# A change to a kernel

A Trainium2 kernel in Tile. Each change is traced through the code before it is run; then its result is given, and at the end why.

## The inputs

From the reference program:

~~~python
D_MODEL = 1024
BATCH = 1
SEQ = 1024
DEPTH = 2
GRID_W = 64
CTX_LEN = 256
EPS = 1e-6
NEG_INF = -1e30
MIX_WIDTH = D_MODEL
A_GROUPS = 4
A_CHUNK = 128
A_WIDTH = MIX_WIDTH // 2
A_GDIM = A_WIDTH // A_GROUPS
B_HEADS = 8
B_WIDTH = MIX_WIDTH - A_WIDTH
B_HDIM = B_WIDTH // B_HEADS
NA_ROWS = 8
NA_COLS = 16
NA_QCB = NA_COLS
NA_KCB = 2 * NA_COLS
C_HEADS = 16
C_KV_HEADS = 4
C_HDIM = D_MODEL // C_HEADS
C_QBLOCK = 128
ROPE_THETA = 10000.0
D_FF = 2816
CONV_W = 3
N_EVEN = (DEPTH + 1) // 2
N_ODD = DEPTH // 2
IN_AB = 2 * A_WIDTH + 3 * B_WIDTH
IN_C = (C_HEADS + 2 * C_KV_HEADS) * C_HDIM
kernel_name = "hybrid_gmlp_natten_gqa_convffn_dit"
_drawn_inputs = setup_inputs
def setup_inputs(seed: int = 0) -> dict:
    key = jax.random.key(seed)
    ks = jax.random.split(key, 24)
    nrm = lambda k, shape, s: jax.random.normal(k, shape, jnp.float32) * s
    return {
        "x": nrm(ks[0], (BATCH, SEQ, D_MODEL), 1.0),
        "c": nrm(ks[1], (BATCH, D_MODEL), 1.0),
        "ctx": nrm(ks[2], (BATCH, CTX_LEN, D_MODEL), 1.0),
        "c_ctx": nrm(ks[3], (D_MODEL,), 1.0),
        "w_ada": nrm(ks[4], (DEPTH, D_MODEL, 6 * D_MODEL), 0.5 * D_MODEL ** -0.5),
        "b_ada": nrm(ks[5], (DEPTH, 6 * D_MODEL), 0.02),
        "norm_g": 1.0 + nrm(ks[6], (DEPTH, 4, D_MODEL), 0.05),
        "w_in_ab": nrm(ks[7], (N_EVEN, D_MODEL, IN_AB), D_MODEL ** -0.5),
        "a_w_s": nrm(ks[8], (N_EVEN, A_GROUPS, A_CHUNK, A_CHUNK), A_CHUNK ** -0.5),
        "a_b_s": 1.0 + nrm(ks[9], (N_EVEN, A_GROUPS, A_CHUNK), 0.1),
        "a_v_g": 1.0 + nrm(ks[10], (N_EVEN, A_WIDTH), 0.05),
        "b_rpb": nrm(ks[11], (N_EVEN, B_HEADS, 2 * NA_ROWS - 1, 2 * NA_COLS - 1), 0.5),
        "w_out_ab": nrm(ks[12], (N_EVEN, MIX_WIDTH, D_MODEL), MIX_WIDTH ** -0.5),
        "w_qkv_c": nrm(ks[13], (N_ODD, D_MODEL, IN_C), D_MODEL ** -0.5),
        "c_q_g": 1.0 + nrm(ks[14], (N_ODD, C_HDIM), 0.05),
        "c_k_g": 1.0 + nrm(ks[15], (N_ODD, C_HDIM), 0.05),
        "w_out_c": nrm(ks[16], (N_ODD, C_HEADS * C_HDIM, D_MODEL), (C_HEADS * C_HDIM) ** -0.5),
        "w_up": nrm(ks[17], (DEPTH, D_MODEL, 2 * D_FF), D_MODEL ** -0.5),
        "conv_w": nrm(ks[18], (DEPTH, CONV_W, 2 * D_FF), CONV_W ** -0.5),
        "conv_b": nrm(ks[19], (DEPTH, 2 * D_FF), 0.02),
        "w_down": nrm(ks[20], (DEPTH, D_FF, D_MODEL), D_FF ** -0.5),
    }
def setup_inputs(seed=0):
    import zlib
    import numpy as np
    out = dict(_drawn_inputs(seed))
    spreads = {}
    factors = {'a_b_s': 2.91, 'a_v_g': 5.235, 'b_rpb': 5.819, 'c_q_g': 8.0, 'c_k_g': 8.0, 'conv_b': 5.538}
    for name, (base, spread) in spreads.items():
        noise = np.random.default_rng([zlib.crc32(name.encode()), seed]).standard_normal(out[name].shape)
        drawn = base * np.exp(spread * noise) if base else spread * noise
        out[name] = __import__('jax').numpy.asarray(drawn.astype(out[name].dtype))
    for name, factor in factors.items():
        out[name] = (out[name] * factor).astype(out[name].dtype)
    return out
~~~

## The kernel

This version passes the check below. Parts that the changes do not touch are left out, as marked.

~~~python
import math
from contextlib import ExitStack, contextmanager
import numpy as np
import concourse.bass as bass
import concourse.tile as tile
from concourse import bass_utils, mybir
F32 = mybir.dt.float32
F32R = mybir.dt.float32r
AF = mybir.ActivationFunctionType
ALU = mybir.AluOpType
AX = mybir.AxisListType
PSUM = bass.MemoryType.PSUM
DRAM = bass.MemoryType.DRAM
P = 128
T = 1024
C = 256
S = T + C
NT = S // P
D = 1024
KD = D // P
# ... lines 21 to 23 left out
NH = DFF // P
HF = 512
# ... lines 26 to 40 left out
class Net:
# ... lines 42 to 48 left out
        self.sp = pool("sp", 4)
        self.dr = pool("dr", 1, space=DRAM)
    def t(self, pool, shape, tag, bufs=None, dt=F32):
        self.n += 1
        kw = {} if bufs is None else {"bufs": bufs}
        return pool.tile(list(shape), dt, tag=tag, name=f"{tag}_{self.n}", **kw)
    def bank(self):
        return self.t(self.b1, [P, 512], "b1")
# ... lines 57 to 67 left out
    def in_order(self, *engines):
        traced = self.nc.cur_bb.bb.instructions
        last = traced[-1]
        yield
        start = next(k for k in reversed(range(len(traced))) if traced[k] is last) + 1
        kinds, before = [e.engine for e in engines], {}
# ... lines 74 to 87 left out
    def split(self, hi, lo, src, hi_eng="s", lo_eng="v"):
        nc = self.nc
        if hi_eng == "s":
            nc.scalar.copy(hi, src)
        else:
            nc.vector.tensor_copy(hi, src)
        if lo_eng == "p":
            nc.gpsimd.tensor_tensor(lo, src, hi.bitcast(F32), op=ALU.subtract)
        else:
            nc.vector.tensor_tensor(lo, src, hi.bitcast(F32), op=ALU.subtract)
    def wload(self, src, shape):
        raw = self.t(self.wp, [P, 1024], "wraw", 3)
# ... lines 100 to 124 left out
        self.ident = c([P, P], "ident")
# ... lines 126 to 130 left out
        self.ones = c([P, 64], "ones")
# ... lines 132 to 153 left out
    def ada_units(self, pool, l, b, bufs, small, acc, turn):
        nc = self.nc
        raw = None
        for k in range(KD + 1):
# ... lines 158 to 162 left out
            if k < KD:
                raw = self.t(pool(), [P, 2048], "awr", bufs)
# ... lines 165 to 170 left out
        pt = turn()
# ... lines 172 to 182 left out
    def steps(self, g, n):
        for _ in range(n):
            next(g, None)
# ... lines 186 to 194 left out
    def gate_row(self, l, which, rows, small):
        nc = self.nc
        q0, off = 2 * which, (3 * which + 2) * D
        raw = self.t(self.dr, [2, D], f"gr{l}{which}")
# ... lines 199 to 233 left out
    def norm_apply(self, batch, xm, mod, ks=range(KD)):
        nc = self.nc
        A, B = mod
# ... lines 237 to 248 left out
    def norm_in(self, segs, xm, mod):
        for batch in self.norm_load(segs):
            self.norm_apply(batch, xm, mod)
# ... lines 252 to 276 left out
    def squares(self, src, ss):
        junk = self.t(self.bj, [P, HF], "bj") if self.junk is None else self.junk
# ... lines 279 to 295 left out
    def unit_rows(self, h, eng="s"):
        ss = self.t(self.sp, [P, 2], "ss2", 8)
# ... lines 298 to 300 left out
        if eng == "s":
# ... lines 302 to 304 left out
    def turned(self, hs, mod, s, put, then=None):
        A, B = mod
        for j0 in range(0, KD, 2):
            ps = self.t(self.bt, [P, 512], "b1")
            for j in (j0, j0 + 1):
                o = ps[:, (j - j0) * 256:(j - j0 + 1) * 256]
                for i, h in enumerate(hs):
                    self.nc.tensor.transpose(o[:, i * P:(i + 1) * P], h[:, j * P:(j + 1) * P], self.ident)
# ... lines 313 to 318 left out
    def split_in_place(self, hi, lo, eng="v"):
        nc = self.nc
        nc.vector.tensor_copy(hi, lo.bitcast(F32))
        (nc.gpsimd if eng == "p" else nc.vector).tensor_tensor(lo, lo.bitcast(F32), hi.bitcast(F32), op=ALU.subtract)
    def xm_turned(self, hs, mod, s, hi, lo):
        self.turned(hs, mod, s, lambda j: self.tmp(), lambda j, x: self.split(hi(j), lo(j), x, "v", "p" if self.junk is not None and j % 2 else "v"))
    def tmp(self):
        if self.junk is not None:
            return self.t(self.pp, [P, 256], "tq", 4)
        self.ntmp = (self.ntmp + 1) % 2
        if self.ntmp:
            self.tm = self.t(self.bm, [P, HF], "bm")
            return self.tm[:, :256]
        return self.tm[:, 256:]
# ... lines 333 to 339 stand in the diff
            self.split(xm[0][k][:, :n], xm[1][k][:, :n], raw[:, :n], "v", eng)
    def out_proj(self, ops, w, groups, gates, src, dst):
        nc = self.nc
        hf = 0
        for tiles in groups:
            ys = {}
            for last in range(2):
                ws = self.wcols(w, hf * HF, HF, KD)
                for t in tiles:
                    ps = self.t(self.by, [P, HF], "by")
                    self.gemm_tok(ps, ops(t), ws)
                    if not last:
                        y, ss = self.t(self.pp, [P, HF], "y", self.yb), self.t(self.sp, [P, 2], "ss2", 8)
                        nc.scalar.copy(y, ps)
# ... lines 354 to 359 left out
    def up_weights(self, l, j, ctx, pool, again=False):
# ... lines 361 to 367 left out
        def part(src):
            hi, lo = self.t(self.wp, [P, 1024], "whi", 4, F32R), self.t(self.wp, [P, 1024], "wlo", 4, F32R)
            n = src.shape[1]
            self.split(hi[:, :n], lo[:, :n], src)
            return [tuple(y[:, c:c + HF].rearrange("p (k n) -> p k n", k=4) for y in (hi, lo)) for c in range(0, n, HF)]
        def sums(i):
            A11, A12, A21, A22 = (r[:, c:c + HF] for r in (load(j), load(NH + j)) for c in (0, HF))
            if i == 1:
                box["s"] = self.t(pool(), [P, 1024], "sw", 1)
            s0, s1 = box["s"][:, :HF], box["s"][:, HF:]
            if i == 1:
                nc.gpsimd.tensor_tensor(s0, A21, A22, op=ALU.add)
                nc.gpsimd.tensor_tensor(s1, s0, A11, op=ALU.subtract)
            else:
                nc.gpsimd.tensor_tensor(s0, A11, A21, op=ALU.subtract)
                nc.gpsimd.tensor_tensor(s1, A12, s1, op=ALU.subtract)
            return part(box["s"])
        def first():
            r = part(load(j))
            if again:
                box.clear()
            return r
        return [first, lambda: sums(1), lambda: sums(2), lambda: part(load(NH + j) if ctx else load(NH + j)[:, HF:])]
    def ffn_up(self, l, ctx, pre, zb, pool, side=None):
        nc = self.nc
        V, G = nc.vector, nc.gpsimd
        add = lambda o, x, y, e=V: e.tensor_tensor(o, x, y, op=ALU.add)
# ... lines 395 to 397 left out
        steps = [self.up_weights(l, j, ctx, pool, 2 <= j < pre) for j in range(NH)]
        ready, state = {}, {}
        X, Xc = {}, []
        def ahead(n):
            while order and len(ready) < n:
                j, i = order.pop(0)
                ready[j, i] = steps[j][i]()
# ... lines 405 to 407 left out
        def product(W, v):
            hi, lo = X[v]
            o = self.t(self.by, [P, HF], "by")
# ... lines 411 to 415 left out
        def plain(Ws):
            o = self.t(self.by, [P, HF], "by")[:, :C]
# ... lines 418 to 431 left out
        def one(j):
# ... lines 433 to 435 left out
            nc.scalar.copy(za[:, HF:], p1)
# ... lines 437 to 451 left out
        def two(j, hook=None):
            za, oa, og, a, d = state.pop(j)
            C11, C12 = za[:, :HF], za[:, HF:]
            S1, S2 = take(j, 1)
            p6 = product(S2, "T2")
            add(C12, p6, C12)
            p5 = product(S1, "T1")
            if hook:
                hook()
            zg = zt()
            C21, C22 = zg[:, :HF], zg[:, HF:]
            nc.scalar.copy(C22, p5)
            S3, S4 = take(j, 2)
            p7 = product(S3, "T3")
            add(C21, p7, C12)
            add(C12, C12, C22, G)
            add(C22, C21, C22, G)
            p3 = product(S4, "B22")
            add(C12, p3, C12)
            if oa is None:
                oa = ot()
                if ctx:
                    conv(oa[:, T:], plain(a), j)
            conv(oa[:, :T], za, j)
            d = d or take(j, 3)
            p4 = product(d[0] if not ctx else d[1], "T4")
            V.tensor_tensor(C21, C21, p4, op=ALU.subtract)
            if og is None:
                og = ot()
                if ctx:
                    conv(og[:, T:], plain(d), NH + j)
            conv(og[:, :T], zg, NH + j)
            nc.scalar.activation(og, og, AF.Silu)
            self.last_gate = V.tensor_tensor(oa, oa, og, op=ALU.mult)
            (nc.scalar if j == NH - 1 and not ctx else nc.sync).dma_start(self.hidD[j], oa[:, :T])
            if ctx:
                c = max(i for i, x in enumerate(self.CUT[:-1]) if x <= j % (NH // 2))
                nc.sync.dma_start(self.hidC[c][j // (NH // 2)][:, :, j % (NH // 2) - self.CUT[c], :], oa[:, T:].rearrange("p (x n) -> p x n", x=2))
        def run(X_, Xc_, hook1, hook2):
# ... lines 491 to 494 left out
            for j in range(NH):
                if j >= pre:
                    one(j)
                if side:
                    self.steps(side, 1 if j % 4 else 2)
                if j == NH - 1:
                    hook1()
                two(j, hook2 if j == NH - 1 else None)
# ... lines 503 to 505 left out
    FORM = {1: ("a11", "b11", None), 2: ("a12", "b21", None), 5: ("a21", "t1", ("a21", "a22", 1)),
            6: ("a21", "t2", ("a21", "a11", 0)), 3: ("a12", "b22", ("a12", "a21", 0)),
            7: ("a11", "t3", ("a22", "a21", 0)), 4: ("a22", "t4", None)}
    def down_sums(self, l, pool):
        nc, w = self.nc, self.a["w_down"][l]
        self.tD[l] = [self.t(self.dr, [P, 2, D], f"tD{l}_{k}") for k in range(NH // 2)]
        sub = lambda o, x, y: nc.gpsimd.tensor_tensor(o, x, y, op=ALU.subtract)
        for k in range(NH // 2):
# ... lines 514 to 520 stand in the diff
            sub(v, v, y)
            yield
# ... lines 523 to 529 stand in the diff
        V, G = nc.vector, nc.gpsimd
        w = self.a["w_down"][l]
        pairs = [(t, t + 4) for t in range(4)] + ([(8, 9)] if ctx else [])
        chunks = [range(x, y) for x, y in zip(self.CUT, self.CUT[1:])]
        res = {}
        cnt = [0, 0, 0]
        def load_b(c, nm):
            f = int(nm[1]) - 1
            res[nm] = []
            for k in chunks[c]:
                x = A()
                if nm[0] == "t":
                    src = self.tD[l][k][:, f % 2, (1 - f // 2) * HF:(2 - f // 2) * HF]
# ... lines 543 to 550 left out
        def load_a(c, nm):
            r, h = int(nm[1]) - 1, int(nm[2]) - 1
            res[nm] = []
            for i, k in enumerate(chunks[c]):
                x = blocks(nm, i)
                nc.sync.dma_start(x, self.hidD[k + h * (NH // 2)][:, r * HF:(r + 1) * HF])
                res[nm].append(x)
            if ctx:
                n = len(chunks[c])
                x = blocks(nm, 4)[:, :n * P]
                nc.sync.dma_start(x.rearrange("p (k n) -> p k n", k=n), self.hidC[c][h][:, r])
                res[nm].append(x)
        def prep(c, nm):
# ... lines 564 to 571 left out
            def weight(i):
                x = self.t(self.wp, [P, 1024], "wlo" if cnt[0] % 2 else "whi", 4, F32R)
                cnt[0] += 1
                self.split(x[:, :HF], x[:, HF:], res[b][i])
                o[1][i] = x[:, :HF], x[:, HF:]
            def hidden(i):
                hi, lo = (x[:, :res[a][i].shape[1]] for x in units(cnt[1]))
                cnt[1] += 1
                self.split(hi, lo, res[a][i])
# ... lines 581 to 583 left out
            sums = [lambda i=i: summed(a, asum, i, G) for i in range(nu)]
            both = lambda f, g: lambda: (f(), g())
            early = [both(f, g) for f, g in zip(early + [lambda: None], sums)]
# ... lines 587 to 591 left out
            m = units.n - units.used
            units.used = nu
            return early + late[:m], late[m:]
        def multiply(o, c, nm, p, k0, k1):
            xs, ws = ops[c, nm]
            n = len(ws)
            for k in range(k0, k1):
# ... lines 599 to 603 left out
        def first():
            for n in range(4):
                weights(n)
        def second():
            load_a(0, "a11")
            for f in sum(prep(*items[0]), []):
                f()
        def run(src, dst, sink):
# ... lines 612 to 614 left out
            def result(r):
                for p in range(len(pairs)):
                    x = rows[r, p] = self.t(self.pp, [P, D], f"y{r}_{p}", 1)
                    for f in range(2):
                        Y[f"{r + 1}{f + 1}", p] = x[:, f * HF:(f + 1) * HF]
# ... lines 620 to 636 left out
            def collect(c, nm, p, o):
                y11, y12, y21, y22 = (Y[q, p] for q in ("11", "12", "21", "22"))
                last = c == len(chunks) - 1
# ... lines 640 to 702 left out
            for n, (c, nm) in enumerate(items):
                weights(n + 4)
                early, late = prep(*items[n + 1]) if n + 1 < len(items) else ([], [])
                last = c == len(chunks) - 1
                np_ = len(pairs)
# ... lines 708 to 739 left out
    def mlp(self, xa, opA, l, ctx, yT, w_out, src, mid, dst, ahead=None, after=None):
# ... lines 741 to 746 left out
        with ExitStack() as e0:
            pool = lambda name, e: e.enter_context(tc.tile_pool(name=f"{name}{l}", reuse_waits="tile", bufs=1))
            xb = pool("xb", e0)
            B = lambda i: self.t(xb, [P, HF], f"xb{i}", 1, F32R)
            with self.banks(out=4, turn=2):
              with self.banks(junk=1, tmp=1):
                with ExitStack() as e1:
                  xb2 = pool("xd", e1)
                  E = lambda dt=F32: self.t(xb2, [P, HF], "xd", 16, dt)
                  with ExitStack() as e2:
# ... lines 757 to 780 left out
                      if l == 0:
                          side = self.ada_queue(lambda: up[0], [(1, b) for b in range(3)], bufs=1, small=lambda tag, p, n: self.t(up[0], [p, n], tag, 1),
                                                acc=lambda: self.t(self.bj, [P, HF], "bj"), turn=lambda: self.t(self.bt, [P, 512], "b1"))
# ... lines 784 to 825 left out
                  blocks = lambda nm, i: self.t(*((xb, [P, HF], f"xb{at[nm] + i}") if nm in at else (self.pp, [P, HF], f"{nm}_{i}")), 1)
                  units = Units(lambda i: B(where[i]), len(where) // 2)
# ... lines 828 to 846 left out
    def even_start(self, segs):
        nc, a, tc = self.nc, self.a, self.tc
        self.tD = {}
        self.es_ts = ExitStack()
        ts = self.es_ts.enter_context(tc.tile_pool(name="ts", reuse_waits="tile", bufs=1, side="right"))
        self.ts = self.down_sums(0, lambda: ts)
# ... lines 853 to 861 left out
        blocks = ((0,1),(1,1),(2,2),(4,2),(6,1),(7,1))
        with tc.tile_pool(name="aw0", reuse_waits="tile", bufs=1) as ap:
            def load(b):
                k0, n = blocks[b]
                res = []
                for h in range(2):
                    raw = self.t(ap, [P, 2048], "awr", 8)[:, :n * 1024].rearrange("p (k n) -> p k n", k=KD)
# ... lines 869 to 871 left out
            def wload(q):
                raw = self.t(self.wp, [P, 1024], "wraw", 3)
                self.w_ld = nc.sync.dma_start(v(raw), a["w_in_ab"][0, q * 256:q * 256 + 256, 0:512].rearrange("(k p) n -> p k n", p=P))
                return raw
            def sums(raws):
                ps = self.t(self.bx, [P, 512], "bx")
                w = raws[0].shape[2]
                for h, raw in enumerate(raws):
                    for k in range(KD):
                        g = k % 4
                        nc.tensor.matmul(ps[32 * g:32 * g + 32, h * w:h * w + w], self.cs[:, k, :], raw[:, k, :],
                                         start=(k < 4), stop=(k >= 4), tile_position=(0, 32 * g))
                rows = self.t(ap, [P, 512], "adar", 2)
                nc.vector.tensor_copy(rows[:, :2 * w], ps[:, :2 * w])
                return rows
            def columns(b, rows):
                k0, n = blocks[b]
                pt = self.bank()
# ... lines 890 to 898 left out
            def multiply(b, os):
                k0, n = blocks[b]
# ... lines 901 to 907 left out
            acc = [self.t(self.b2, [P, 2, 512], "b2") for _ in range(2)]
# ... lines 909 to 934 left out
    def even_in(self, mod, ready, seg1):
# ... lines 936 to 942 left out
        with tc.tile_pool(name="in0", reuse_waits="tile", bufs=1) as ip:
            xms = [self.xm0, self.xm_tiles(ip, 644)]
            ada = self.ada_queue(lambda: ip, [(0, 1), (0, 2)], bufs=2, small=lambda tag, p, n: self.t(self.tp, [P, 650], "t", 6)[:p, :n],
                                 acc=lambda: self.t(self.bx, [P, 512], "bx"), turn=self.bank)
            def part(wts, kind, ns, c):
# ... lines 948 to 986 left out
            def first(ps, c0, w, i0):
                for i in range(2):
                    tmp = self.t(self.tp, [P, 650], "t", 6)[:, :w]
                    nc.scalar.activation(tmp, ps[:, i, :w], AF.Gelu_apprx_tanh)
                    nc.scalar.dma_start(uD[0][i0 + i][:, c0:c0 + w], tmp)
            self.norm_apply(ready[0], xms[0], mod, range(4))
            for i in range(2):
                first(self.u_acc[i], 0, 384, 2 * i)
            self.norm_apply(ready[0], xms[0], mod, range(4, KD))
            rest = self.norm_load(seg1)
            for i0 in (0, 2):
                ps = self.t(self.b2, [P, 2, 512], "b2")
# ... lines 999 to 1001 left out
                first(ps, 384, 256, i0)
# ... lines 1003 to 1005 left out
            for i in range(2):
                part(wu[i:i + 1], "u", [i], 1)
            part(wu[2:], "u", [2, 3], 1)
# ... lines 1009 to 1011 left out
            self.split(ws[:, :, 0, :], ws[:, :, 1, :], wsr)
# ... lines 1013 to 1017 left out
            def gmlp(ps, t):
                vg = self.t(self.tp, [P, 650], "t", 6)[:, :512]
                nc.scalar.activation(vg, ps, AF.Gelu_apprx_tanh)
                st = self.t(self.sp, [P, 6], "bst", 2)
                nc.vector.bn_stats(st, vg)
                mv = self.t(self.sp, [P, 2], "bmv", 2)
# ... lines 1024 to 1029 left out
                self.split(vh, vl, vg)
                def mix():
                    p2 = self.t(self.b2, [P, 4, 256], "b2")
# ... lines 1033 to 1037 left out
                    nc.scalar.copy(sg, p2[:, :, P:])
# ... lines 1039 to 1043 left out
                    for g in range(4):
                        nc.scalar.dma_start(self.yT[g][:, t * P:(t + 1) * P], us[:, g])
                return mix
            wv = self.wcols(a["w_in_ab"][0], 512, 512, KD)
            lag = Lag(2)
            for t in range(NT):
                ps = self.bank()
# ... lines 1051 to 1057 stand in the diff
                ps = self.bank()
                self.gemm_tok(ps, xs(t), wv)
                vv = self.t(self.hp, [P, D], "h", self.hbufs)[:, :512]
                nc.scalar.copy(vv, ps)
                self.steps(ada, 1)
                self.steps(self.ts, 1)
                if t >= 8:
                    nc.scalar.dma_start(self.VD[8 + t], vv)
                    continue
                for w, k0 in enumerate(self.KCOL):
                    for y in (2 * t, 2 * t + 1):
                        nc.scalar.dma_start(self.VD[4 * w + y // 4, y % 4 * 32:y % 4 * 32 + 32], vv[(y % 2) * 64 + k0:(y % 2) * 64 + k0 + 32])
            qk = [(8 + i, "q", i) for i in range(4)] + [(12 + i, "k", i) for i in range(4)]
            for g, grp in enumerate((qk[0::4] + qk[1::4], qk[2::4] + qk[3::4])):
                wts = [wcol(nt) for nt, _, _ in grp]
                for c in range(2):
# ... lines 1074 to 1077 left out
                    for wt, (_, kind, i) in zip(wts, grp):
                        part([wt], kind, [i], c)
                        next(ada, None)
                        self.steps(self.ts, 1)
            for _ in ada:
                pass
    KCOL = (0, 8, 24, 32)
    CASE = (0, 1, 1, 2)
    def na_load(self, np_, p):
        nc = self.nc
        qs, ks = (self.t(np_, [P, S], x, 1) for x in ("qs", "ks"))
        Vs = self.t(np_, [P, 18, P], "Vs", 1)
# ... lines 1090 to 1093 left out
    def even_attn(self, es):
        nc, a, tc = self.nc, self.a, self.tc
        L = 384
        grid = lambda x: x[:, :T].rearrange("p (r c) -> p r c", c=64)
        with tc.tile_pool(name="na", reuse_waits="tile", bufs=2) as np_, self.banks(one=3, two=2, out=1):
            bias = [[self.t(np_, [P, L + C], f"bias{x}{i}", 1) for i in range(6)] for x in range(2)]
# ... lines 1100 to 1106 left out
            units = []
            for p in range(4):
                units += [dict(p=p, t=None, half=f, w=w, case=3 * f + self.CASE[w]) for f, w in ((0, 0), (1, 0), (0, 1), (0, 2), (1, 1), (1, 2), (0, 3), (1, 3))]
                units += [dict(p=p, t=t, half=None, w=None) for t in (8, 9)]
            def scores(u):
                qs, ks, Vs = u["pr"]
                local = u["t"] is None
                f, w = u["half"], u["w"]
                hs = [slice(x * 64, x * 64 + 64) for x in range(2)]
                ps = [self.t(self.b2, [P, 1024], "b2") for _ in hs]
                if local:
                    q = lambda h: qs[h, (4 * f + w) * P:(4 * f + w + 1) * P]
                    k0 = self.KCOL[w]
                    for o, h in zip(ps, hs):
                        nc.tensor.matmul(o[:, 128:512].rearrange("p (r c) -> p r c", c=32), q(h), grid(ks[h])[:, 4 * f:4 * f + 12, k0:k0 + 32], start=True, stop=True)
# ... lines 1122 to 1126 left out
                for x, o in enumerate(ps):
                    ng = self.t(self.sp, [P, 1], "ng", 6)
                    if local:
                        sc = self.t(np_, [P, L + C], "sc", 4)
# ... lines 1131 to 1135 left out
            def exps(u):
                u["pt"] = []
                u["dg"] = self.t(np_, [P, 2, P], "dg", 4)
                local = u["t"] is None
                for x, (sc, ng) in enumerate(u["ex"]):
                    pt = self.t(np_, [P, L + C], "pt", 8)[:, :L + C if local else C]
                    sm = self.t(self.sp, [P, 1], "sm1", 6)
                    ri = self.t(self.sp, [P, 1], "ri", 6)
                    nc.scalar.activation(pt, sc, AF.Exp, bias=ng, scale=-1.0 if local else 1.0, accum_out=sm)
# ... lines 1145 to 1175 stand in the diff
                    for x in range(2):
                        h = slice(x * 64, x * 64 + 64)
                        nc.tensor.matmul(po[h, :P], Vs[:, kt, h], pT[:, x, i, :], start=(i == 0), stop=(i == len(kts) - 1))
                if u["t"] is None:
                    f, w = u["half"], u["w"]
                    v = lambda x: x.rearrange("p (r c) -> p r c", c=16)
                    nc.vector.tensor_tensor(grid(u["ya"])[:, 8 * f:8 * f + 8, 16 * w:16 * w + 16], v(po[:, :P]), v(u["rb"]), op=ALU.mult)
                else:
                    nc.vector.tensor_tensor(u["ya"][:, u["t"] * P:(u["t"] + 1) * P], po[:, :P], u["rb"], op=ALU.mult)
                if u["t"] == 9:
                    nc.sync.dma_start(self.yT[4 + u["p"]], u["ya"])
            pr, xp = self.pr0, None
            pinned = ExitStack()
            pinned.enter_context(self.in_order(nc.tensor, nc.vector, nc.scalar))
            for n in range(len(units) + 3):
                if n < len(units):
                    u = units[n]
                    p, i = u["p"], n % 10
                    if i == 0:
                        ya = self.t(np_, [P, S], "ya", 2)
                        if p:
                            pr = nxt
                        if p < 3:
                            nxt = self.na_load(np_ if p % 2 == 0 else self.n0, p + 1)
                    u["pr"], u["ya"] = pr, ya
                    scores(u)
                    if p < 3:
# ... lines 1203 to 1216 stand in the diff
                    self.es_ts.close()
                    xp = es.enter_context(tc.tile_pool(name="xp", reuse_waits="tile", bufs=1, side="right"))
                    xm = self.xm_tiles(xp)
                if 35 <= n < 42:
                    self.out_load(xm, n - 35, self.yT, 0, HF, self.t(np_, [P, HF], "raw", 2), "pp")
            pinned.close()
            self.out_load(xm, 7, self.yT, 0, HF, self.t(np_, [P, HF], "raw", 2), "v")
        return xp, xm
    def odd_tabs(self):
        nc, a = self.nc, self.a
        x = self.t(self.pp, [P, D], "y0_2", 1)
        gk, gq = x[:, :64], x[:, 64:128]
        tabs = []
        for i, nm in enumerate(("c_k_g", "c_q_g")):
            g = gq if i else gk
            nc.sync.dma_start(g, a[nm][0:1, :].partition_broadcast(P))
            tb = self.t(self.pp, [P, D], f"y0_{i}", 1).rearrange("p (a b c) -> p a b c", a=8, b=2)
            nc.sync.dma_start(tb, a["k_rope"])
            b3 = lambda x: x.rearrange("p (o n) -> p o n", o=1).to_broadcast([P, 8, x.shape[1]])
            nc.vector.tensor_tensor(tb[:, :, 0, :], tb[:, :, 0, :], b3(g), op=ALU.mult)
            nc.vector.tensor_tensor(tb[:, :, 1, 0:32], tb[:, :, 1, 0:32], b3(g[:, 32:64]), op=ALU.mult)
            nc.vector.tensor_tensor(tb[:, :, 1, 32:64], tb[:, :, 1, 32:64], b3(g[:, 0:32]), op=ALU.mult)
            if i:
                nc.vector.tensor_scalar(tb, tb, 0.125, None, op0=ALU.mult)
            tabs.append(tb)
        self.tabs = tabs, gk
    def odd_ahead(self, A, B, mod):
        self.xs1 = {}
        def turn(hs, t0, s, hi, lo):
            self.xm_turned(hs, mod, s, hi, lo)
            for i in range(2):
                c = slice(i * P, (i + 1) * P)
                self.xs1[t0 + i] = [(hi(j)[:, c], lo(j)[:, c]) for j in range(KD)]
# ... lines 1250 to 1257 left out
        def pair(t):
# ... lines 1259 to 1263 left out
            if t0 < 8:
                c = slice((t0 % 4) * P, (t0 % 4 + 2) * P)
                turn([hs[t0], hs[t]], t0, 0, lambda j: op[j][:, c], lambda j: op[KD + j][:, c])
            else:
                x = [x.rearrange("p (x n) -> p x n", x=2) for x in op]
                turn([hs[t0], hs[t]], t0, 1, lambda j: x[j][:, 0], lambda j: x[j][:, 1])
        return sink
    def odd_in(self, xs0, B):
# ... lines 1272 to 1277 left out
        self.vP = self.t(self.dr, [P, 4, NT, 64], "vP")
# ... lines 1279 to 1281 left out
        def rms_rope(ps, nh, tb, g):
# ... lines 1283 to 1286 left out
            nc.scalar.copy(z, ps)
            nc.scalar.activation(sq, ps, AF.Square)
            ms = self.t(self.sp, [P, 8], "ms", 4)
# ... lines 1290 to 1292 left out
            if tb is None:
# ... lines 1294 to 1296 left out
            nc.gpsimd.tensor_tensor(sv[:, :, 0:32], zv[:, :, 32:64], bc(tb[:, 1, 0:32]), op=ALU.mult)
            nc.gpsimd.tensor_tensor(sv[:, :, 32:64], zv[:, :, 0:32], bc(tb[:, 1, 32:64]), op=ALU.mult)
# ... lines 1299 to 1302 left out
        def turn(src, n, dst):
            cnt[1] += 1
            h = self.t(self.pp, [P, D], ("h", "y0_3", "h", "y0_4")[cnt[1] % 4], 2 if cnt[1] % 2 == 0 else 1)[:, :n * P].rearrange("p (a b) -> p a b", a=n)
            for c in range(0, n, 4):
                pk = self.t(self.bt, [P, 4, P], "b1")
                for i in range(4):
                    nc.tensor.transpose(pk[:, i, :].bitcast(F32R), src[c + i], self.identr)
                nc.scalar.copy(h[:, c:c + 4], pk)
            nc.sync.dma_start(dst, h)
# ... lines 1312 to 1328 left out
        def queries(t, wv, qb):
# ... lines 1330 to 1332 left out
            lag.push(lambda: turn([qq[:, h].rearrange("p a b -> p (a b)") for h in range(4)], 4, self.qP[t // 2][:, qb * 4:qb * 4 + 4, (t % 2) * P:(t % 2 + 1) * P]))
        W = a["w_qkv_c"][0]
        wv, wk = self.wcols(W, 1280, 256, KD), self.wcols(W, 1024, 256, KD)
        for ts in (range(4), range(4, NT)):
            for f, w in ((vals, wv), (keys, wk)):
                for t in ts:
# ... lines 1339 to 1344 left out
        for ts in (range(4), range(4, 8)):
            for qb, wq in zip((2, 3), wqs):
                for t in ts:
                    queries(t, wq, qb)
            if ts[0] == 0:
# ... lines 1350 to 1359 left out
    def load_keys(self, pool, kv):
        hi, lo = (self.t(pool, [P, S], f"{tag}_{kv}", 1, F32R) for tag in ("k1", "k2"))
# ... lines 1362 to 1365 left out
        x = self.t(pool, [P, NT, 64], f"Vs_{kv}", 1)
# ... lines 1367 to 1372 left out
    def odd_attn(self, es):
        nc, tc = self.nc, self.tc
        with tc.tile_pool(name="ga", reuse_waits="tile", bufs=2) as gp, self.banks(two=1, turn=3, out=2):
            blocks = [dict(p=p, g=g, q=q) for p in range(4) for g in range(4) for q in range(2)]
            was = lambda n: blocks[n] if 0 <= n < len(blocks) else None
            def begin(b):
                if b["q"] == 0:
                    self.Q = b["Q"] = self.Q if b is blocks[0] else self.load_q(gp, b["p"], 4 * b["g"], 3)
# ... lines 1381 to 1384 left out
                b["q2"] = self.t(gp, [P, 4, P], "q2", 3, F32R)
                nc.sync.dma_start(b["q2"][0:64].bitcast(F32), self.qP[b["p"]][0:64, 4 * b["g"]:4 * b["g"] + 4, c])
                b["ng"] = self.t(self.sp, [P, 4], "ng4", 4)
            def maxima(b, h):
                ps = self.t(self.b2, [P, 1536], "b2")
# ... lines 1390 to 1392 left out
            def rounded(b):
                b["mr"] = self.t(gp, [P, 4], "mr", 2, F32R)
                nc.scalar.copy(b["mr"], b["ng"])
            def shift(b):
                ps = self.t(self.bt, [P, 512], "b1")
                for h in range(4):
                    nc.tensor.matmul(ps[:, h * P:(h + 1) * P], b["mr"][:, h:h + 1].to_broadcast([P, P]), self.identr, start=True, stop=True)
                nc.scalar.copy(b["q2"][64:P], ps[64:P].rearrange("p (h q) -> p h q", h=4))
            def scores(b, k):
                if k == 0:
                    b["pT"] = self.t(gp, [P, NT, 512], "pT", 2)
                ps = self.t(self.bt, [P, 512], "b1")
# ... lines 1405 to 1407 left out
                nc.scalar.activation(b["pT"][:, k], ps, AF.Exp)
            two = lambda x, i: x.rearrange("p (a b q) -> p a b q", a=2, b=2)[:, :, i]
            out = lambda x, i: x[i * 64:i * 64 + 64].rearrange("p (a q) -> p a q", a=2)
            def values(b, k0, k1):
                if k0 == 0:
                    b["po"] = self.t(self.by, [P, 512], "by")
                for k in range(k0, k1):
# ... lines 1415 to 1435 stand in the diff
                ya = self.t(gp, [P, 256], "ya", 4)
                nc.vector.tensor_tensor(ya, b["po"][:, :256], rb, op=ALU.mult)
# ... lines 1438 to 1447 stand in the diff
            for h in range(4):
                maxima(blocks[0], h)
            rounded(blocks[0])
# ... lines 1451 to 1503 stand in the diff
        return self.a["x"][0, t * P:(t + 1) * P, :] if t < 8 else self.a["ctx"][0, (t - 8) * P:(t - 7) * P, :]
    def run(self):
        nc, a, tc, es = self.nc, self.a, self.tc, self.es
        dram = lambda tag, n: [self.t(self.dr, [P, D], f"{tag}{t}") for t in range(n)]
        hM, hF, hG = dram("hM", NT), dram("hF", NT), dram("hG", 8)
        self.yT = [self.t(self.dr, [P, S], f"yT{i}") for i in range(KD)]
        self.yT1 = [self.t(self.dr, [P, T], f"yU{i}") for i in range(KD)]
# ... lines 1511 to 1514 left out
        with self.work(5), self.banks(one=3, two=2, ada=1):
# ... lines 1516 to 1521 left out
        xp, xm0 = self.even_attn(xs)
        def mixer_in(B):
            self.odd_in(xs, B)
        self.mlp(xp, xm0, 0, True, self.yT, a["w_out_ab"][0], self.h0, at(hM), at(hF),
                 self.odd_ahead, mixer_in)
        xs = ExitStack()
        xp, xm0 = self.odd_attn(xs)
        with xs:
            self.mlp(xp, xm0, 1, False, self.yT1, a["w_out_c"][0], at(hF), at(hG), lambda t: self.out[0, t * P:(t + 1) * P, :])
def shape_constants():
    ident = np.eye(P, dtype=np.float32)
# ... lines 1533 to 1539 left out
    return {"k_ident": ident, "k_rope": rope}
def bias_windows(rpb):
    res = []
    for f in range(2):
        for q0, k0 in ((0, 0), (16, 8), (48, 32)):
            qr, qc, kr, kc = np.ix_(8 * f + np.arange(8), q0 + np.arange(16), 4 * f + np.arange(12), k0 + np.arange(32))
# ... lines 1546 to 1584 left out
~~~

## The check

Each version is built for the chip and then run in the instruction-level simulator with its race detector on. The run must end, and the outputs must be finite and agree with the reference within bounds. A version can fail by a data race, a semaphore race, a deadlock, NaN or inf, wrong values, a read of memory that it has not written, or a refusal by the build. The simulator fills memory that was never written with NaN and refuses most reads of bytes that still belong to an earlier tile. Tile gives a tile its slot at its first write; tiles of one tag take their slots in the order in which the code first writes them, while other ready work may be reordered; a deadlock over slots is found when the kernel is built. The race detector takes semaphore waits and drains, with what follows from them, as order. Queue order serves between TensorE's matmuls and transposes, except in the row-tile case below; on another engine it does not order a compute instruction's write after an earlier compute instruction's read, whatever the distance. It also counts as data races, when nothing orders them, two engines on one PSUM bank and 32-partition quadrant, reads included; two matmuls from different row tiles of one tiling mode into one bank and quadrant; and two Pool instructions in which different Q7 cores both read or both write the same 16 partitions, the cores being counted from each operand's start partition. A wait on an engine's compute instruction covers its earlier compute instructions. Most reads of SBUF or PSUM bytes last written under another tensor's name are refused, padding included.

## Change 1, to the kernel above

~~~diff
--- before.py
+++ after.py
@@ -333,7 +333,9 @@
     def out_load(self, xm, k, yT, c0, n, raw, eng):
         nc = self.nc
         nc.sync.dma_start(raw[:, :n], yT[k][:, c0:c0 + n])
-        if eng == "pp":
+        if eng == "sp":
+            self.split(xm[0][k][:, :n], xm[1][k][:, :n], raw[:, :n], "s", "p")
+        elif eng == "pp":
             nc.gpsimd.tensor_scalar(xm[0][k][:, :n], raw[:, :n], 1.0, 1.0, op0=ALU.mult, op1=ALU.mult)
             nc.gpsimd.tensor_tensor(xm[1][k][:, :n], raw[:, :n], xm[0][k][:, :n].bitcast(F32), op=ALU.subtract)
         else:
@@ -514,7 +516,7 @@
             r = self.t(pool(), [P, 2, D], "ts", 1)
             for h in range(2):
                 i = k + h * (NH // 2)
-                nc.sync.dma_start(r[:, h], w[i * P:(i + 1) * P, :])
+                self.tc.keep_in_program_order(nc.sync.dma_start(r[:, h], w[i * P:(i + 1) * P, :]))
             yield
             (x, y), (u, v) = ((r[:, h, :HF], r[:, h, HF:]) for h in range(2))
             sub(y, y, x)
@@ -523,7 +525,7 @@
             sub(x, v, x)
             sub(u, v, u)
             yield
-            nc.sync.dma_start(self.tD[l][k], r)
+            self.tc.keep_in_program_order(nc.sync.dma_start(self.tD[l][k], r))
             yield
     def ffn_down(self, l, ctx, A, blocks, units):
         nc = self.nc
@@ -1051,7 +1053,6 @@
                 self.gemm_tok(ps, xs(t), wv)
                 lag.push(gmlp(ps, t))
                 self.steps(ada, 1)
-                self.steps(self.ts, 1)
             lag.flush()
             wv = self.wcols(a["w_in_ab"][0], 2048, 512, KD)
             for t in range(NT):
@@ -1145,31 +1146,38 @@
                     nc.gpsimd.tensor_tensor(ri, sm, self.mone, op=ALU.pow)
                     nc.gpsimd.tensor_scalar(u["dg"][:, x], self.ident, ri, None, op0=ALU.mult)
                     u["pt"].append(pt)
-            def turns(u):
-                pT = u["pT"] = self.t(np_, [P, 2, 5, P], "pT", 3)
-                n = 5 if u["t"] is None else 2
-                jobs = [(0, 0, 4, "s"), (1, 0, 4, "v"), (0, 4, 5, "s"), (1, 4, 5, "s")] if n == 5 else [(0, 0, 2, "s"), (1, 0, 2, "s")]
-                tail = None
-                for x, b0, b1, e in jobs:
-                    if b1 - b0 == 4:
-                        tb, o = self.bank(), 0
-                    else:
-                        tb = tail = self.bank() if tail is None else tail
-                        o = x * (b1 - b0) * P
-                    for i in range(b0, b1):
-                        nc.tensor.transpose(tb[:, o + (i - b0) * P:o + (i - b0 + 1) * P], u["pt"][x][:, i * P:(i + 1) * P], self.ident)
-                    if b1 - b0 == 4:
-                        (nc.scalar.copy if e == "s" else nc.vector.tensor_copy)(pT[:, x, b0:b1, :], tb.rearrange("p (b q) -> p b q", q=P))
-                m = n % 4
-                nc.scalar.copy(pT[:, :, n - m:n, :], tail[:, :2 * m * P].rearrange("p (x b q) -> p x b q", x=2, b=m))
-            def sums(u):
-                po = u["po"] = self.t(self.by, [P, 512], "by")
-                for x in range(2):
-                    nc.tensor.matmul(po[x * 64:x * 64 + 64, 256:384], self.ones, u["dg"][:, x], start=True, stop=True)
-                u["rb"] = self.t(np_, [P, P], "rb", 2)
-                nc.scalar.copy(u["rb"], po[:, 256:384])
+            def turns(u, v):
+                def sums(o):
+                    if v:
+                        for x in range(2):
+                            nc.tensor.matmul(o[x * 64:x * 64 + 64], self.ones, v["dg"][:, x], start=True, stop=True)
+                        v["rb"] = self.t(np_, [P, P], "rb", 2)
+                copies = [nc.scalar.copy, nc.vector.tensor_copy]
+                if u:
+                    pT = u["pT"] = self.t(np_, [P, 2, 5, P], "pT", 3)
+                    def turn(o, x, b0, b1):
+                        for i in range(b0, b1):
+                            nc.tensor.transpose(o[:, (i - b0) * P:(i - b0 + 1) * P], u["pt"][x][:, i * P:(i + 1) * P], self.ident)
+                    if u["t"] is None:
+                        for x in range(2):
+                            tb = self.bank()
+                            turn(tb, x, 0, 4)
+                            copies[x](pT[:, x, 0:4, :], tb.rearrange("p (b q) -> p b q", q=P))
+                    m, b0 = (1, 4) if u["t"] is None else (2, 0)
+                tb = self.bank()
+                if u:
+                    for x in range(2):
+                        turn(tb[:, x * m * P:], x, b0, b0 + m)
+                full = u and m == 2
+                rb = self.bank() if full else tb
+                o = rb[:, :P] if full else rb[:, 2 * P:3 * P]
+                sums(o)
+                if u:
+                    nc.scalar.copy(pT[:, :, b0:b0 + m, :], tb[:, :2 * m * P].rearrange("p (x b q) -> p x b q", x=2, b=m))
+                if v:
+                    nc.scalar.copy(v["rb"], o)
             def values(u):
-                po = u["po"]
+                po = self.t(self.by, [P, 512], "by")
                 pT, Vs = u["pT"], u["pr"][2]
                 kts = [4 * u["w"] + u["half"] + i for i in range(3)] + [16, 17] if u["t"] is None else [16, 17]
                 for i, kt in enumerate(kts):
@@ -1203,14 +1211,14 @@
                         for c, at in ((0, 2), (3, 3), (1, 5), (4, 7), (2, 8), (5, 9)):
                             if i == at:
                                 load_bias(p + 1, c)
-                if 0 <= n - 2 < len(units):
-                    turns(units[n - 2])
-                if 0 <= n - 3 < len(units):
-                    sums(units[n - 3])
-                    values(units[n - 3])
+                was = lambda i: units[i] if 0 <= i < len(units) else None
+                if n >= 2:
+                    turns(was(n - 2), was(n - 3))
+                if was(n - 3):
+                    values(was(n - 3))
                 if n < len(units):
                     exps(u)
-                if n < 34:
+                if n % 2 and n < 34:
                     self.steps(self.ts, 1 if n < 33 else 99)
                 if n == 34:
                     self.es_na.close()
@@ -1415,21 +1423,18 @@
                     for i in range(2):
                         nc.tensor.matmul(out(b["po"][:, :256], i), self.KV[b["g"]][2][:, k], two(b["pT"][:, k], i), start=(k == 0), stop=(k == NT - 1))
             def sums(b):
-                for i in range(2):
-                    nc.tensor.matmul(out(b["po"][:, 256:], i), self.ones, two(b["acc"][:, 0], i), start=True, stop=True)
-            def first(b):
-                pT = b["pT"]
-                x = b["part"] = self.t(gp, [P, 512], "part", 2)
-                nc.gpsimd.tensor_tensor(x, pT[:, 0], pT[:, 1], op=ALU.add)
-                for k in (2, 3, 4):
-                    nc.gpsimd.tensor_tensor(x, x, pT[:, k], op=ALU.add)
+                for x in (b["part"], b["acc"]):
+                    for i in range(2):
+                        nc.tensor.matmul(out(b["po"][:, 256:], i), self.ones, two(x, i), start=(x is b["part"]), stop=(x is b["acc"]))
+            def first(b, k0, k1):
+                if k0 == 0:
+                    b["part"] = self.t(gp, [P, 512], "part", 3)
+                x = b["part"]
+                for k in range(max(1, k0), k1):
+                    nc.gpsimd.tensor_tensor(x, x if k > 1 else b["pT"][:, 0], b["pT"][:, k], op=ALU.add)
             def second(b):
-                b["acc"] = self.t(gp, [P, 2, 512], "acc", 2)
-                nc.vector.tensor_tensor(b["acc"], b["pT"][:, 5:7], b["pT"][:, 7:9], op=ALU.add)
-            def third(b):
-                x = b["acc"]
-                for y in (x[:, 1], b["pT"][:, 9], b["part"]):
-                    nc.vector.tensor_tensor(x[:, 0], x[:, 0], y, op=ALU.add)
+                b["acc"] = self.t(gp, [P, 512], "acc", 3)
+                nc.vector.tensor_tensor(b["acc"], b["pT"][:, NT - 2], b["pT"][:, NT - 1], op=ALU.add)
             def result(b):
                 rb = self.t(gp, [P, 256], "rb", 2)
                 nc.vector.reciprocal(rb, b["po"][:, 256:])
@@ -1438,10 +1443,9 @@
                 c0 = (2 * b["p"] + b["q"]) * P
                 for i in range(2):
                     nc.sync.dma_start(self.yT1[2 * b["g"] + i][:, c0:c0 + P], ya[:, i * P:(i + 1) * P])
-            ts = self.down_sums(1, lambda: gp)
             pinned = ExitStack()
             pinned.enter_context(self.in_order(nc.tensor, nc.vector, nc.scalar))
-            xp = None
+            xp, ts = None, self.down_sums(1, lambda: gp)
             begin(blocks[0])
             begin(blocks[1])
             self.load_keys(gp, 2)
@@ -1451,53 +1455,54 @@
             for h in range(2):
                 maxima(blocks[1], h)
             shift(blocks[0])
-            for n in range(len(blocks) + 1):
-                b, b1, b2, last = was(n), was(n + 1), was(n + 2), was(n - 1)
+            for n in range(len(blocks) + 2):
+                b, b1, b2, last, last2 = was(n), was(n + 1), was(n + 2), was(n - 1), was(n - 2)
                 if n == 0:
                     self.load_keys(gp, 3)
                 if b2:
                     begin(b2)
-                self.steps(ts, 2)
                 if n == 29:
                     self.es_g.close()
                     xp = es.enter_context(tc.tile_pool(name="xq", reuse_waits="tile", bufs=1, side="right"))
                     xm = self.xm_tiles(xp)
-                if n >= 29:
-                    for k in range(3 * (n - 29), min(KD, 3 * (n - 28))):
-                        self.out_load(xm, k, self.yT1, 0, HF, self.t(gp, [P, 512], "raw", 2), "pp")
+                self.steps(ts, 1 + n % 2)
                 if b:
                     scores(b, 0)
+                if last2:
+                    sums(last2)
                 if last:
-                    second(last)
                     values(last, 5, NT)
+                if last2:
+                    result(last2)
                 if b1:
                     maxima(b1, 2)
-                if last:
-                    third(last)
                 if b:
                     for k in (1, 2, 3, 4):
                         scores(b, k)
-                    first(b)
+                    first(b, 0, 5)
                 if b1:
                     maxima(b1, 3)
-                    rounded(b1)
                 if b:
                     scores(b, 5)
+                if b1:
+                    rounded(b1)
                 if last:
-                    sums(last)
+                    second(last)
                 if b:
                     values(b, 0, 5)
                 if b1:
                     shift(b1)
                 if b2:
                     maxima(b2, 0)
-                if last:
-                    result(last)
                 if b:
                     for k in (6, 7, 8, 9):
                         scores(b, k)
+                    first(b, 5, NT - 2)
                 if b2:
                     maxima(b2, 1)
+                if 29 <= n < 33:
+                    for k in (2 * (n - 29), 2 * (n - 29) + 1):
+                        self.out_load(xm, k, self.yT1, 0, HF, self.t(gp, [P, 512], "raw", 2), "sp")
             pinned.close()
         return xp, xm
     def h0(self, t):
~~~

### Trace

1. The hunks, in order:
   - `out_load`: a new branch `"sp"`, a ScalarE copy to `xm[0][k]` and a Pool subtract to `xm[1][k]`, both from `raw`.
   - `down_sums`: the sync DMAs to `ts` and to `tD` go through `tc.keep_in_program_order`.
   - `even_in`: one `self.steps(self.ts, 1)` leaves the gmlp loop.
   - `even_attn`: `sums` merges into `turns(u, v)`; its columns move from the `by` bank to a `b1` bank; `values` allocates `po`; `ts` steps only on odd trips.
   - `odd_attn`: `first`/`second`/`third` become `first(b, k0, k1)`/`second`; `part` takes 3 slots, `acc` is [P, 512] with 3; `sums` accumulates two matmuls; `sums` and `result` run one trip later; `rounded` and `out_load` move; `ts` is stepped 1 + n % 2; the loop gains a trip.

2. `out_load`. `split(..., "s", "p")` does `nc.scalar.copy(hi, src)`, then `nc.gpsimd.tensor_tensor(lo, src, hi.bitcast(F32), op=ALU.subtract)`. All three operands are SBUF tiles starting at partition 0, so Pool touches no PSUM. `raw[:, :n]` is written by the DMA just above under the same name. Both readers release `raw`, and Tile orders the subtract after the copy, since it reads `hi`.

3. `down_sums` program order. Does pinning close a cycle over the single `ts` slot? For one k the order is two loads, four subtracts, one store; the next k's load needs the release after that store. Loads and stores pinned in this order agree with the slot order, and the Pool subtracts depend only on earlier loads and earlier subtracts. No edge points backwards. The definition of `keep_in_program_order` is not printed, nor whether lines 74 to 87 use it; its acceptance of a DMA stays unverified.

4. Does the `ts` generator finish before `es_ts.close()`? NH // 2 is 11, with four yields each: 44. `even_in` now gives 10 steps from the second t loop and 2·2·4 = 16 from the qk loops: 26. The odd trips n = 1..31 give 16, making 42. At n = 33 the test `n % 2 and n < 34` holds and 99 steps are asked, so the last store is emitted. The close comes at n = 34, after it.

5. `turns(u, v)` over trips.
   - n = 2: u = unit 0 (local), v = None. Two banks take four transposes each, copied by ScalarE and VectorE. The third takes block 4 of x = 0 at columns 0:128 and of x = 1 at 128:256; the copy reads :256 as x=2, b=1. `sums` does nothing and no `rb` is read.
   - n = 3: v = unit 0; the ones matmuls write columns 256:384, partitions 0–63 and 64–127, then the copy fills `v["rb"]`.
   - n = 10: u = unit 8, m = 2, so the transposes fill all 512 columns. `full` is true and a second bank gives `rb[:, :P]`; v = unit 7 exists.
   - n = 42: u = None, so `full` short-circuits before `m`; the ones matmuls are the first write of `tb`.

   Every column read was written.

6. Does `start=True` of the ones matmul damage the transposes in the same bank? The Trainium skill's PSUM page says the flag clears bits, not data, and the transposes accumulate nothing. The ones operand has 128 rows, so no second row tile arises; the two halves are different column tiles. The two readers are both ScalarE copies emitted after all writes of that bank, so Tile's same-bank tracking orders them with no concurrent VectorE reader.

7. Slots in `even_attn`. `b1` has three banks; a local trip takes three, a full one two, and each is released by copies emitted before the next trip's transposes. PE, VectorE and ScalarE are pinned in that same order, so no backward wait exists. `dg` has 4 slots: written in `exps` at n, read at n + 3 before that trip's `exps`, so three are live. `pT` has 3, two live. `by` has one: `values` writes `po`, VectorE reads `po[:, :P]` with SBUF `rb`, one PSUM input. `rb` is written in `turns` before `values` of the same unit.

8. `odd_attn` totals. NT = 10. `first(b, 0, 5)` runs k = 1..4: pT0 + ... + pT4. `first(b, 5, 8)` adds pT5, pT6, pT7. `second` makes pT8 + pT9. Each slice enters once, and each Pool add follows the `scores` that write its slice. Shapes: `part` and `acc` are [P, 512], and `two(x, i)` gives [P, 2, 128], matching `out(po[:, 256:], i)`.

9. Accumulation in `sums`. Order: part i=0 start, part i=1 start, acc i=0, acc i=1. Would the second start wipe the first's bits? The PSUM page puts the zero region at the bank times the written quadrants; i=0 writes partitions 0–63 and i=1 64–127, so the regions are disjoint and the acc matmuls add. Does it clear an open `values` group in columns :256? For block n, `values` runs 0..4 in trip n and 5..9 in trip n + 1; `sums(last2)` runs in trip n + 2, after `stop` at k = 9. Other `values` go to the other `by` bank.

10. Slots there. `by` has two: at trip n, `result(last2)` comes before `values(b, 0, 5)`, leaving only `last` live. `pT` has two: the last readers of last2's (`second`, `values`) ran in trip n − 1, and Pool's `first` in trip n − 2. `part` and `acc`: at most two live before the next allocation. Bytes per partition: `part` 4096 to 6144, `acc` 8192 to 6144, growth zero.

11. Ends and moved calls. At n = 32 `second` and `values` of block 31 run; at n = 33 its `sums` and `result`. `rounded(b1)` still follows `maxima(b1, 3)` and precedes `shift(b1)`. `ts`: through n = 28 there are 15 + 28 = 43 steps, at n = 29 two more, 45. `out_load` covers k = 0..7 over n = 29..32, reading columns 0:512 of `yT1`, whose blocks (n < 16) have results by trip 17. Writes pending then start at column 768.

12. Does `es_g.close()` at n = 29 free keys still in use? Block 27 is the last with g = 1, and its `values` end in trip 28. Later blocks use keys 2 and 3, loaded into `gp`. The moved `sums` reads only `part`, `acc`, `ones` and `po`.

13. Weighing. No step ended in a fault. The riskiest new access is the two-matmul sum into a bank that also held `values`; `values(last, 5, NT)` one trip before `sums(last2)` closes it. What remains is the unseen `keep_in_program_order`. The forecast is a pass.

Verdict before the run: it passes the check (chance of passing: 80 in 100).

### Result

The version passed the check. It also gave the right result on a Trainium2 chip.

## Why change 1 passed

A near version read memory that it had not written, or went out of bounds:

~~~text
RuntimeError: Attempt to read data for sbuf tensor pT_3365_17143 (id: 2381) accessed memory that's potentially conflicting with
  - xb30_2933_14470 (line 54, 
~~~

From that version to this one:

~~~diff
--- before.py
+++ after.py
@@ -1427,10 +1427,10 @@
                     for i in range(2):
                         nc.tensor.matmul(out(b["po"][:, 256:], i), self.ones, two(x, i), start=(x is b["part"]), stop=(x is b["acc"]))
-            def first(b):
-                pT = b["pT"]
-                x = b["part"] = self.t(gp, [P, 512], "part", 3)
-                nc.gpsimd.tensor_tensor(x, pT[:, 0], pT[:, 1], op=ALU.add)
-                for k in range(2, NT - 2):
-                    nc.gpsimd.tensor_tensor(x, x, pT[:, k], op=ALU.add)
+            def first(b, k0, k1):
+                if k0 == 0:
+                    b["part"] = self.t(gp, [P, 512], "part", 3)
+                x = b["part"]
+                for k in range(max(1, k0), k1):
+                    nc.gpsimd.tensor_tensor(x, x if k > 1 else b["pT"][:, 0], b["pT"][:, k], op=ALU.add)
             def second(b):
                 b["acc"] = self.t(gp, [P, 512], "acc", 3)
@@ -1480,5 +1480,5 @@
                     for k in (1, 2, 3, 4):
                         scores(b, k)
-                    first(b)
+                    first(b, 0, 5)
                 if b1:
                     maxima(b1, 3)
@@ -1498,4 +1498,5 @@
                     for k in (6, 7, 8, 9):
                         scores(b, k)
+                    first(b, 5, NT - 2)
                 if b2:
                     maxima(b2, 1)
~~~

The place most easily broken is the Pool sum over `pT`, which `scores` fills one slice at a time. The rule comes from the check's statement, and the message enforces it here: most reads are refused where the bytes were last written under another tensor's name.

In the passing version `scores(b, 0)` and the loop `(1, 2, 3, 4)` write slices 0 to 4 before `first(b, 0, 5)` reads them. `scores(b, 5)` and the loop `(6, 7, 8, 9)` come before `first(b, 5, NT - 2)`, which reads 5 to 7. Tile can make a read wait only for a write the code has already issued.

The near version called `first(b)` straight after slices 1 to 4, and its loop `range(2, NT - 2)` ran to k = 7. Slices 5, 6 and 7 had no write under that `pT`, so no dependency could hold the adds back. The message fits: a `pT` tile read over bytes that `xb30` had left. The message does not name the slice; likely it is k = 5, the first unwritten one. Only the split of `first` and its two calls differ.

The trace in hindsight. Step 8 decided it: "each Pool add follows the `scores` that write its slice", with the split 1..4 and 5..7, is exactly what the near version lacked. The last step ranked the two-matmul sum as the riskiest access instead; that is a ranking, and step 9 closes it.

Recounted: 26 + 16 = 42 generator steps before n = 33 against 44 yields; 43 through n = 28, then 45; `part` 4096 to 6144 bytes and `acc` 8192 to 6144, zero growth.

Step 3 rested on the unprinted `keep_in_program_order`; the pass settles that the build accepts it there. Step 12 took from left-out lines that `es_g` holds the keys of groups 0 and 1.

To carry over. When a reduction over slices of one tile is moved or regrouped, match each slice read with a write of that tile issued earlier in program order; Tile cannot order a read after a write that comes later in the code.
